# A change to a kernel

A Trainium2 kernel in raw Bass. Each change is traced through the code before it is run; then its result is given, and at the end why.

## The inputs

From the reference program:

~~~python
D_MODEL = 1024
BATCH = 1
SEQ = 256
DEPTH = 2
D_MIX = D_MODEL
ATT_HEADS = 8
ATT_HD = 64
D_ATT = ATT_HEADS * ATT_HD
D_CONV = 256
CONV_GROUPS = 4
CONV_K = 31
D_RNN = 256
RNN_BLOCKS = 4
RNN_BD = D_RNN // RNN_BLOCKS
RNN_CONV_K = 4
RG_C = 8.0
Q_BLOCK = 128
EPS = 1e-6
Q0, Q1 = 0, D_ATT
K0, K1 = Q1, Q1 + D_ATT
V0, V1 = K1, K1 + D_ATT
F0, F1 = V1, V1 + ATT_HEADS
C0, C1 = F1, F1 + 2 * D_CONV
R0, R1 = C1, C1 + D_RNN
G0, G1 = R1, R1 + D_RNN
N_IN = G1
PEER_HEADS = 8
N_KEYS = 128
N_EXPERTS = N_KEYS * N_KEYS
D_KEY = 256
D_HALF = D_KEY // 2
TOPK = 16
TOK_CHUNK = 128
GRID_W = 64
CTX_LEN = 256
N_EVEN = (DEPTH + 1) // 2
N_ODD = DEPTH // 2
MIX_WIDTH = D_MODEL
DA_HEADS = 4
DA_DK = 64
DA_DV = 2 * DA_DK
MLA_HEADS = 4
MLA_NOPE = 128
MLA_ROPE = 64
MLA_V = 128
MLA_Q_LORA = 256
MLA_KV_LORA = 128
EV_IN = 3 * DA_HEADS * 2 * DA_DK + MLA_Q_LORA + MLA_KV_LORA + MLA_ROPE
NA_HEADS = 16
NA_DH = 64
NA_KH = 8
NA_KW = 16
D_FF = -(-8 * D_MODEL // (3 * 256)) * 256
def setup_inputs(seed=0):
    out = dict(first_inputs(seed))
    for name, value in second_inputs(seed + 1).items():
        if name != "x":
            out[name + "_2"] = value
    return out
def setup_inputs(seed=0):
    import zlib
    import numpy as np
    out = dict(_drawn_inputs(seed))
    spreads = {}
    factors = {'norm1_g': 4.226,
     'conv_dw_b': 3.557,
     'conv_ln_g': 5.264,
     'conv_ln_b': 5.631,
     'rg_b_r': 8.0,
     'rg_b_i': 8.0,
     'norm2_g': 4.131,
     'final_g': 5.522,
     'norm_mix_g_2': 3.751,
     'da_q_g_2': 7.094,
     'da_k_g_2': 8.0,
     'da_lq1_2': 64.0,
     'da_lk1_2': 64.0,
     'da_lq2_2': 8.0,
     'da_lk2_2': 8.0,
     'da_out_g_2': 3.143,
     'mla_q_a_g_2': 8.0,
     'mla_kv_a_g_2': 8.0,
     'mla_q_g_2': 8.0,
     'mla_k_g_2': 8.0,
     'mla_kr_g_2': 8.0,
     'na_q_g_2': 8.0,
     'na_k_g_2': 8.0,
     'na_rpb_2': 7.107}
    for name, (base, spread) in spreads.items():
        noise = np.random.default_rng([zlib.crc32(name.encode()), seed]).standard_normal(out[name].shape)
        drawn = base * np.exp(spread * noise) if base else spread * noise
        out[name] = __import__('jax').numpy.asarray(drawn.astype(out[name].dtype))
    for name, factor in factors.items():
        out[name] = (out[name] * factor).astype(out[name].dtype)
    return out
~~~

## The kernel

This version passes the check below. Parts that the changes do not touch are left out, as marked.

~~~python
import math
from contextlib import ExitStack
import numpy as np
import concourse.bass as bass
from concourse import mybir
F32 = mybir.dt.float32
F32R = mybir.dt.float32r
BF16 = mybir.dt.bfloat16
U32 = mybir.dt.uint32
ALU = mybir.AluOpType
ACT = mybir.ActivationFunctionType
AXX = mybir.AxisListType.X
P = 128
# ... lines 14 to 20 left out
PH, TOPK, NKEY = 8, 16, 128
NQ = 4
EQ = NKEY // NQ
BT = T // EQ
R = 8
RAW, SPL = 4, 4
LEAD = 3
MV = 4
FF = 2816
KF = FF // P
NEG = -1e30
EPS = 1e-6
LAM_INIT = 0.2
N_IN, N_OUT, N_WQ = 20, 8, 16
N_EV = 18
VALUE_MM = [0, 1, 2, 5, 8]
N_PEER = 2 * NKEY
# ... lines 38 to 45 stand in the diff
MOD0 = L * N1
SB = [MOD0, MOD0 + PROJ[0] + N_OUT + N_FIN + N_FOUT]
NTILES = SB[1] + PROJ[1] + N_OUT + N_FIN + N_FOUT
MODB = 12
# ... lines 50 to 56 stand in the diff
for _name, _w in ([(f"{n}{l}", w) for l in range(L) for n, w in (
        ("g1_", C), ("g2_", C), ("bf", 1), ("cw", 2 * TAPS), ("cb", 2), ("lg", 2), ("lb", 2),
        ("rw", 2 * RTAPS), ("rb", 2), ("wr", 2 * P), ("wi", 2 * P), ("br", 2), ("bi", 2), ("lam", 2),
        ("wf", C * HEADS), ("mb", N_MOD), ("gm", C), ("gf", C))] +
        [("gfin", C), ("cc", 2 * C), ("daq", 1), ("dak", 1), ("lq", 2), ("lk", 2), ("dao", 1),
         ("mqa", 2), ("mkva", 1), ("mqn", 1), ("mqr", 1), ("mk", 1), ("mkr", 1), ("naq", 1), ("nak", 1),
         ("pick", 2), ("ident", P), ("ones", P), ("half", P), ("rot", P),
         ("mask", P), ("iota", P), ("cos", T), ("sin", T)]):
    CONST[_name] = (_at, _w)
# ... lines 66 to 75 left out
def weight_stream(i):
    out = []
    for l in range(L):
# ... lines 79 to 85 left out
        for kind, q, _ in PHASES:
            out.append((u if kind == "u" else v)[q * EQ:(q + 1) * EQ])
# ... lines 88 to 105 left out
def constants(i):
    c = np.zeros((P, NCONST), np.float32)
    def put(name, a):
        at, w = CONST[name]
        a = np.asarray(a)
        c[:a.shape[0], at:at + w] = a
# ... lines 112 to 178 left out
def key_blocks(i):
    k = np.stack([i["peer_k1"], i["peer_k2"]], 2)
    return np.ascontiguousarray(k.transpose(0, 4, 1, 2, 3).reshape(L, P, 2 * PH * NKEY))
# ... lines 182 to 200 left out
def last(it):
    return isinstance(it, int) and it == EQ // R - 1
def build(nc, wts, mod_d, cst_d, keys_d, mla_d, bias_d, x_d, ctx_d, out_d, stop_after=None):
    ctx = ExitStack()
    with ctx:
# ... lines 206 to 208 left out
        def S(name):
            if name not in sems:
                sems[name] = ctx.enter_context(nc.semaphore(name))
            return sems[name]
# ... lines 213 to 223 left out
        arena = sb("arena", [P, NAR])
        eps = sb("eps", [P, 1])
        zero = sb("zero", [P, P])
        zerob = zero.bitcast(BF16)
        zerow = zerob[:, 0:2 * P].unsqueeze(1).broadcast_to([P, 2, 2 * P])
# ... lines 229 to 234 left out
        bank = [ctx.enter_context(nc.psum_tensor(f"bank{i}", [P, 512], F32)) for i in range(8)]
        XS = slice(T, T2)
        def k(name, a=0, b=None):
            at, w = CONST[name]
            return K[:, at + a:at + (w if b is None else b)]
        top = [0]
        def area(*dims, at=None):
            n = int(np.prod(dims))
            o = top[0] if at is None else at
            top[0] = o + n
            assert o + n <= NAR, (o, n)
            a = arena[:, o:o + n]
            if len(dims) == 2:
                a = a.rearrange("p (a b) -> p a b", a=dims[0])
            if len(dims) == 3:
                a = a.rearrange("p (a b c) -> p a b c", a=dims[0], b=dims[1])
            return a
        GH = [area(EQ, T, at=0), area(EQ, T, at=EQ * T)]
        acc = area(2, 2, 512, at=0)
        top[0] = 0
        cvA, cvG, yconv, cen, sqc = (area(2, T) for _ in range(5))
        ypad, rpad = area(2, T + TAPS - 1), area(2, T + RTAPS - 1)
        gateG, xr, rg, ig, la, aa, th, m2, bx, hs = (area(2, T) for _ in range(10))
        qT, kT = area(4, T), area(4, T)
        vtok = area(2, 512)
        fz = [area(T) for _ in range(6)]
        cum, ncum = area(T), area(T)
        sel = area(HEADS, P)
        sc = [area(3 * P) for _ in range(2)]
        assert top[0] <= 16384
        top[0] = 16384
        mixT = area(C, T)
        hi0 = top[0]
# ... lines 268 to 270 left out
        Pm = [area(3 * P) for _ in range(2)]
        PT = [arena[:, i * 3 * P:(i + 1) * 3 * P] for i in range(2)]
        cT = area(2, HEADS)
        top[0] = 16384
        keysT = area(16, P)
        assert top[0] <= hi0
        qs0 = top[0]
        qs = [area(T) for _ in range(2)]
        w1 = area(P)
        g0 = top[0]
        def half(n):
            return area(n // 2).bitcast(BF16)
        if12h = half(2 * T).rearrange("p (a b) -> p a b", a=2)
        gpart = half(3 * T).rearrange("p (a b) -> p a b", a=3)
        grest = area(T)
        Boh = [half(BT * EQ).rearrange("p (a b c) -> p a b c", b=EQ, c=2) for _ in range(2)]
        Bg = [half(3 * BT * EQ).rearrange("p (d a b c) -> p d a b c", d=3, b=EQ, c=2) for _ in range(2)]
# ... lines 288 to 304 stand in the diff
        assert top[0] <= g0
        raw, vda = area(12, T2, at=0), area(4, 512)
        raw2, vml = area(12, T2), area(4, 512)
        sqg = [area(2, T2) for _ in range(2)]
        top[0] = hi0
        sq2 = area(C, T2)
        gA, gF = area(C, 2), area(C, 2)
        mix2 = sq2
        HA4 = HA[:, :].rearrange("p (a c t) -> p a c t", a=2, c=C)
# ... lines 314 to 319 left out
        mlaw = area(24 * P, at=hi0).rearrange("p (a b) -> p a b", b=P)
        top[0] = hi0 + C * T2 + 4 * C
        AT = [area(4, P) for _ in range(2)]
        sqd = [area(T2) for _ in range(2)]
        rtmp = [sqd[0][:, i * T:(i + 1) * T] for i in range(2)]
        grt32, grr32 = area(32), area(32)
        assert top[0] <= NAR
        Pb = sqg
        hid, sg = area(KF, T2, at=0), [area(T2) for _ in range(2)]
        qN, kN, vN = area(C, T, at=0), area(C, T2), area(4, D)
        NB = 4
        nab = [area(2, T) for _ in range(NB)]
        assert top[0] <= hi0 - 2048
# ... lines 333 to 367 left out
        def slot_value(i, it=0):
            return 16 * (i // RAW + 1) + 16 * (R // RAW) * it
        @block.sync
        def _(sp):
# ... lines 372 to 391 left out
        def _(pe):
            def mm(out, lhsT, rhs, first, last):
                return nc.tensor.matmul(out, lhsT, rhs, start=first, stop=last)
# ... lines 395 to 400 left out
            def norm_sums(name, first, count):
                n = 2 * blocks_of(name)
                if first == 0:
                    mm(bank[7][:, 0:n], zero[:, :], K[:, 0:n], True, False)
                for c in range(first, first + count):
# ... lines 406 to 408 left out
                if first + count == C:
                    mm(bank[7][:, 0:n], zero[:, :], K[:, 0:n], False, True).then_inc(S("norm_ss"), 1)
            def norm_spread(name):
                pe.wait_ge(S("norm_ri"), NORMS.index(name) + 1)
                for tb in range(blocks_of(name)):
                    m = mm(spread_bank(name)[:, tb * P:(tb + 1) * P], rr8[:, 2 * tb:2 * tb + 1].broadcast_to([P, P]), ident, True, True)
# ... lines 415 to 428 left out
            def value_tile(i, j, tts, first, ready=None):
                w = high(i)
                xs = [slice(first + tt * P, first + (tt + 1) * P) for tt in range(tts)]
# ... lines 432 to 450 left out
            def mod_block(l, b):
                if b not in [a for a, _ in MODS]:
# ... lines 453 to 472 left out
            for l in range(L):
# ... lines 474 to 517 left out
                pe.wait_ge(S("mod_out"), 3 * l + 1)
# ... lines 519 to 574 left out
                pe.wait_ge(S("keys_in"), 16 * (l + 1))
                for j in range(N_WQ + 1):
                    if j < N_WQ:
                        if j >= 2:
                            pe.wait_ge(S("qs_ev"), N_WQ * l + j - 1)
                        feature_tile(t0 + N_IN + N_OUT + j, bank[j % 2][:, 0:T], *Hx,
                                     ready=None if j else lambda c: SPLITS[f"n2.{l}"][0] + c // 2 + 1)
                    if j == 1:
                        mod_turn(l, 11)
# ... lines 584 to 599 stand in the diff
                        if kind == "u":
                            pe.wait_ge(S("h_ev"), NKEY * l + q * EQ + s + 1 + R * it)
                            feature_tile(base + s, bank[s % 2][:, 0:T], *Hx, it)
                            return
                        gh, gl = Hh[:, s % MV, 0:T], Hl[:, s % MV, 0:T]
                        w = high(base + s, it)
                        pe.wait_ge(S("mv_lo"), NKEY * l + q * EQ + s + 1 + R * it)
                        for g in (gh, gl):
                            for i in range(4):
                                mm(bank[4 + i][:, :], g[:, (i // 2) * P:(i // 2 + 1) * P], wide(w, i % 2), False, False)
                        w = rest(base + s, it)
                        for i in range(4):
                            m = mm(bank[4 + i][:, :], gh[:, (i // 2) * P:(i // 2 + 1) * P], wide(w, i % 2), False, False)
                        m.then_inc(S("tile_done"), 1)
                    def gate(s, it=0, qb=qb):
                        n = NKEY * l + qb * EQ + s + R * it
                        pe.wait_ge(S("a_ready"), n + 1)
                        pe.wait_ge(S("b_ready"), n + 1)
                        after(pe, S("gm_ev"), n - 1)
                        for i in range(BT):
                            for part in range(3):
                                m = mm(bank[2 + s % 2][:, i * EQ:(i + 1) * EQ], Aoh[s % 2][:, i // 2, :, i % 2],
# ... lines 622 to 628 stand in the diff
                            pe.wait_ge(S("gate_ready"), l + 1)
                            for tt in range(2):
                                for i in range(3):
                                    m = nc.tensor.transpose(bank[2 + tt][:, i * P:(i + 1) * P], gte[:, tt, i, :], ident)
                                m.then_inc(S("gt_mm"), 1)
                        pe.wait_ge(S("gt_ev"), 2 * (l + 1))
                        for i, what in enumerate(GATED_U1):
# ... lines 636 to 642 stand in the diff
                            if qb is not None:
                                gate(s, it)
                            tile(s, it)
                    steps(pe, EQ // R, False, body)
                for i in range(4):
                    m = mm(bank[4 + i][:, :], zerob[:, 0:P], zerow, False, True)
                m.then_inc(S("acc_done"), 1)
                for n in range(4):
# ... lines 651 to 662 left out
            def group_sum(j, first, srcs, ones_, width):
                pe.wait_ge(S("gn_sq"), j + 1)
                if j - first >= 4:
                    pe.wait_ge(S("gn_out"), j - 3)
                for n in range(srcs):
                    m = mm(bank[4 + (j - first) % 4][:, 0:width], ones_, sqg[j % 2][:, n, 0:width], n == 0, n == srcs - 1)
# ... lines 669 to 675 left out
            def token_spread(t, out, ri):
                pe.wait_ge(S("tn_ri"), t + 1)
                for tb in range(4):
                    m = mm(out[:, tb * P:(tb + 1) * P], ri[:, 2 * tb:2 * tb + 1].broadcast_to([P, P]), ident, True, True)
# ... lines 680 to 698 left out
            for l in range(L):
# ... lines 700 to 710 left out
                if l == 0:
# ... lines 712 to 766 left out
                    for n in range(34):
# ... lines 768 to 779 left out
                        if 18 <= n < 22:
                            h = n - 18
                            pe.wait_ge(S("u_exp"), 15)
                            token_sum(G_DA + h, bank[1][:, 8 * h:8 * h + 8], sqd[h % 2].unsqueeze(1), 1)
# ... lines 784 to 866 left out
        def _(act):
            def norm_square(name, x, first, count):
                nc.scalar.activation(squares_of(name)[:, first:first + count, :], x[:, first:first + count, :], ACT.Square)\
                    .then_inc(S("norm_sq"), count)
# ... lines 871 to 883 left out
            def split_high(name, srcs):
                for n, (o, x_) in enumerate(srcs):
# ... lines 886 to 897 left out
            hi(LEAD - 1)
# ... lines 899 to 905 left out
            nc.scalar.activation(col[:, 62:64], bank[6][:, 0:2], ACT.Exp).then_inc(S("lam_exp"), 1)
            act.wait_ge(S("x_in"), 16)
            for l in range(L):
# ... lines 909 to 915 left out
                def evac(i, out, src, func=ACT.Copy, scale=1.0):
                    act.wait_ge(S("tile_done"), l * N1 + i + 1)
                    nc.scalar.activation(out, src, func, scale=scale).then_inc(S("proj_ev"), 1)
                    hi(l * N1 + i + LEAD)
                for i in range(16):
                    b = bank[i % 4][:, 0:T]
                    if i < 2:
                        evac(i, cvA[:, i, :], b)
                        if i == 1:
                            act.wait_ge(S("fz_ready"), l + 1)
                            nc.scalar.activation(fz[1][0:HEADS, :], fz[2][0:HEADS, :], ACT.Exp, scale=-1.0).then_inc(S("fexp"), 1)
                            act.wait_ge(S("lam_abs"), l + 1)
                            nc.scalar.activation(col[:, 2:4], col[:, 0:2], ACT.Exp, scale=-1.0).then_inc(S("lamexp"), 1)
# ... lines 929 to 942 left out
                    if i == 13:
                        act.wait_ge(S("loga"), l + 1)
                        nc.scalar.activation(aa[:, :, :], la[:, :, :], ACT.Exp).then_inc(S("rnn_exp"), 1)
# ... lines 946 to 957 left out
                for n in range(4):
# ... lines 959 to 963 left out
                    hi(l * N1 + 16 + n + LEAD)
# ... lines 965 to 967 left out
                for h in range(HEADS + 2):
                    if h < HEADS:
# ... lines 970 to 974 left out
                        nc.scalar.activation(Pm[h % 2][:, 0:P], sc[h % 2][:, 0:P], ACT.Exp, bias=nm[:, 0:1],
                                             accum_out=sm[:, 0:1])
                        nc.scalar.activation(Pm[h % 2][:, P:], sc[h % 2][:, P:], ACT.Exp, bias=nm[:, 1:2],
# ... lines 978 to 1006 left out
                for m_ in range(N_OUT + 1):
                    if m_ < N_OUT:
                        act.wait_ge(S("tile_done"), l * N1 + N_IN + m_ + 1)
                        hi(l * N1 + N_IN + m_ + LEAD)
# ... lines 1011 to 1015 left out
                mod_evac(l, 11)
                for j in range(N_WQ):
                    act.wait_ge(S("tile_done"), l * N1 + N_IN + N_OUT + j + 1)
                    if j >= 2:
                        act.wait_ge(S("s_mm"), N_WQ * l + j - 1)
                    if j == 0:
                        act.wait_ge(S("h_out"), SPLITS[f"n2.{l}"][1])
                    nc.scalar.copy(qs[j % 2][:, :], bank[j % 2][:, 0:T]).then_inc(S("qs_ev"), 1)
# ... lines 1024 to 1032 stand in the diff
                        act.wait_ge(S("tile_done"), base + s - MV + 1 + R * it)
                        act.wait_ge(S("setup"), 1)
                        nc.scalar.copy(Hh[:, s % MV, 0:T], GH[q % 2][:, bass.ds(it * R + s, 1), :]
                                       .rearrange("p o t -> p (o t)")).then_inc(S("mv_hi"), 1)
                    def following_high(it, s):
                        if last(it) and s == R - 1 and following[0] == "v":
                            act.wait_ge(S("gm_ev"), NKEY * l + (following[1] + 1) * EQ)
                            for s_ in range(2):
                                h_high(s_, 0, following[1], base + EQ)
                    if kind == "v":
                        def body(it, q=q, base=base):
                            for s in range(R):
                                if s + 2 < R or not last(it):
                                    h_high(s + 2, it, q, base)
                                following_high(it, s)
                                hi_next[0] = base + s + LEAD
                                hi(base + s + LEAD, it)
                        steps(act, EQ // R, False, body, True)
                        hi_next[0] = base + EQ + LEAD
                        continue
                    if q >= 2:
# ... lines 1054 to 1059 stand in the diff
                            o = GH[q % 2][:, bass.ds(it * R + s, 1), :].rearrange("p o t -> p (o t)")
                            nc.scalar.activation(o, bank[s % 2][:, 0:T], ACT.Gelu_apprx_tanh).then_inc(S("h_ev"), 1)
                            hi_next[0] = base + s + LEAD
                            hi(base + s + LEAD, it)
                    steps(act, EQ // R, False, body, True)
                    hi_next[0] = base + EQ + LEAD
                if l == L - 1:
                    act.wait_ge(S("ctx_in"), 16)
# ... lines 1068 to 1076 left out
            def squares(j, srcs, width, bufs=2):
                if j >= 2:
                    act.wait_ge(S("gn_ss"), j - 1)
                for n, s_ in enumerate(srcs):
                    m = nc.scalar.activation(sqg[j % 2][:, n, 0:width], s_, ACT.Square)
                m.then_inc(S("gn_sq"), 1)
            def group_root(j, first, count, width):
                act.wait_ge(S("gn_ss"), j + 1)
                b = bank[4 + (j - first) % 4][:, 0:width]
                nc.scalar.activation(b, b, ACT.Sqrt, bias=eps[:, :], scale=1.0 / count).then_inc(S("gn_rt"), 1)
            def token_root(j, count):
                act.wait_ge(S("gn_ss"), G_MLA + j + 1)
                after(act, S("tn_ri"), j - 1)
                nc.scalar.activation(grt8[j % 2], bank[4 + j % 2][:, 0:8], ACT.Sqrt, bias=eps[:, :],
                                     scale=1.0 / count).then_inc(S("gn_rt"), 1)
# ... lines 1092 to 1101 left out
            def norm_shift(l, name, sh):
                for n, (c, s_) in enumerate(pieces_of(name)):
# ... lines 1104 to 1107 left out
            for l in range(L):
# ... lines 1109 to 1124 left out
                if l == 0:
                    srcs = [[raw[:, i, :]] for i in range(8)] + [[raw[:, 8, :], raw[:, 9, :]], [raw[:, 10, :]], [raw[:, 11, :]]]
                    counts = [64] * 8 + [256, 128, 64]
                    for i in range(16):
# ... lines 1129 to 1140 left out
                        hi(b1 + i + LEAD)
# ... lines 1142 to 1155 left out
                    for n in range(34):
                        if n < 32:
# ... lines 1158 to 1163 left out
                            for i in range(2 if hh < 4 else 1):
                                m = nc.scalar.activation(Pb[n % 2][:, i, 0:nk], bank[2 * (n % 2) + i][:, 0:nk], ACT.Exp,
# ... lines 1166 to 1190 left out
                else:
                    for i in range(24):
# ... lines 1193 to 1207 left out
                        hi(b1 + i + LEAD)
                    for n in range(32, 66):
                        if n < 64:
# ... lines 1211 to 1213 left out
                            nc.scalar.activation(Pb[n % 2][:, 0, :], Pb[n % 2][:, 1, :], ACT.Exp, bias=col[:, a0:a0 + 1],
# ... lines 1215 to 1227 left out
                for m_ in range(C + 1):
                    if m_ < C:
                        act.wait_ge(S("tile_done"), b2 + m_ + 1)
                        hi(b2 + m_ + LEAD)
# ... lines 1232 to 1236 left out
                for m_ in range(KF):
# ... lines 1238 to 1241 left out
                    hi(b3 + 2 * m_ + LEAD)
                    act.wait_ge(S("tile_done"), b3 + 2 * m_ + 2)
                    hi(b3 + 2 * m_ + 1 + LEAD)
                b4 = b3 + N_FIN
                act.wait_ge(S("hid"), KF * (l + 1))
                for n in range(KF):
# ... lines 1248 to 1250 left out
                    hi(b4 + n + LEAD)
# ... lines 1252 to 1255 left out
        def _(dve):
            v = nc.vector
            order = [0]
            def link(ins):
                order[0] += 1
                ins.then_inc(S("dve_order"), 1)
                return order[0]
            def seq(ins):
                dve.wait_ge(S("dve_order"), link(ins))
            def mod_add(l, a, b):
                dve.wait_ge(S("mod_tp"), MODB * l + b)
                v.tensor_tensor(modv[l][:, 4 * a:4 * b, :], mturn(a)[:, 8 * a:8 * b].rearrange("p (a b) -> p a b", b=2),
                                k(f"mb{l}", 4 * a, 4 * b).unsqueeze(2).broadcast_to([P, 4 * (b - a), 2]), ALU.add)\
                    .then_inc(S("mod_out"), 1)
            lo_next = [0]
            def lo(upto, it=0):
                while lo_next[0] <= min(upto, (NTILES if stop_after is None else stop_after) - 1):
                    i = lo_next[0]
                    if any(a <= i < b for a, b in POOL_TILES):
                        lo_next[0] += 1
                        continue
                    if any(i == b for _, b in POOL_TILES):
                        dve.wait_ge(S("lo_done"), i)
                    dve.wait_ge(S("hi_done"), i + 1 + R * it)
                    v.tensor_tensor(Wl[:, i % SPL], ring[:, i % RAW], Wh[:, i % SPL], ALU.subtract).then_inc(S("lo_done"), 1)
                    lo_next[0] += 1
            def split_low(name, srcs):
                for n, (o, x_, h_) in enumerate(srcs):
# ... lines 1284 to 1304 left out
            def log1p(u, s1, s2, acc):
                seq(v.tensor_scalar(s1, u, 2.0, None, ALU.add))
# ... lines 1307 to 1310 left out
                for n in (13, 11, 9, 7, 5, 3):
                    seq(v.scalar_tensor_tensor(out=acc, in0=acc, scalar=1.0 / n, in1=s2, op0=ALU.add, op1=ALU.mult))
                seq(v.scalar_tensor_tensor(out=acc, in0=acc, scalar=1.0, in1=s1, op0=ALU.add, op1=ALU.mult))
# ... lines 1314 to 1323 left out
            lo(LEAD - 1)
            dve.wait_ge(S("lam_exp"), 1)
            seq(v.tensor_tensor(nlam[:, :], col[:, 62:63], col[:, 63:64], ALU.subtract))
            seq(v.tensor_scalar(nlam[:, :], nlam[:, :], LAM_INIT, None, ALU.add))
            for l in range(L):
# ... lines 1329 to 1336 left out
                seq(v.tensor_copy(sel[0:HEADS, :, :], ident[0:HEADS, 0:HEADS].unsqueeze(2).broadcast_to([HEADS, HEADS, P])))
                lo(t0 + 1 + LEAD)
                dve.wait_ge(S("f_mm"), l + 1)
                seq(v.tensor_scalar(z, bank[4][0:HEADS, 0:T], k(f"bf{l}")[0:HEADS, :], None, ALU.add))
                v.scalar_tensor_tensor(out=za, in0=z, scalar=-1.0, in1=z, op0=ALU.mult, op1=ALU.max).then_inc(S("fz_ready"), 1)
                lo(t0 + 2 + LEAD)
# ... lines 1343 to 1345 left out
                seq(v.scalar_tensor_tensor(out=z, in0=fz[5][0:HEADS, :], scalar=-2.0, in1=z, op0=ALU.mult, op1=ALU.add))
                seq(v.memset(fz[3][0:HEADS, :], 1.0))
                seq(v.tensor_tensor_scan(cum[0:HEADS, :], fz[3][0:HEADS, :], z, 0.0, ALU.mult, ALU.add))
                v.tensor_scalar(ncum[0:HEADS, :], cum[0:HEADS, :], -1.0, None, ALU.mult).then_inc(S("cum_ready"), 1)
                lo(t0 + 3 + LEAD)
# ... lines 1351 to 1353 left out
                seq(v.scalar_tensor_tensor(out=col[:, 18:20], in0=col[:, 16:18], scalar=2.0, in1=col[:, 18:20],
                                           op0=ALU.mult, op1=ALU.add))
# ... lines 1356 to 1358 left out
                lo(t0 + 5 + LEAD)
                dve.wait_ge(S("proj_ev"), N_EV * l + 6)
                def conv(out, src, taps, w, b, span, last):
                    for j in span:
                        for c in range(2):
                            if j == 0:
                                last[c] = link(v.tensor_scalar(out[:, c, :], src[:, c, 0:T], w[:, c * taps:c * taps + 1],
                                                               b[:, c:c + 1], ALU.mult, ALU.add))
                            else:
                                dve.wait_ge(S("dve_order"), last[c])
                                last[c] = link(v.scalar_tensor_tensor(
                                    out=out[:, c, :], in0=src[:, c, j:j + T], scalar=w[:, c * taps + j:c * taps + j + 1],
                                    in1=out[:, c, :], op0=ALU.mult, op1=ALU.add))
                ends = [0, 0]
                conv(xr, rpad, RTAPS, k(f"rw{l}"), k(f"rb{l}"), range(RTAPS), ends)
                dve.wait_ge(S("dve_order"), ends[1])
# ... lines 1375 to 1377 left out
                def gate_bias(i):
                    dve.wait_ge(S("bc_mm"), 5 * l + i + 2)
                    src = bank[6 - i % 2][:, :].rearrange("p (a b) -> p a b", a=2)
                    mk = k("mask").unsqueeze(1).broadcast_to([P, 2, P])
                    dst = biasT[:, 2 * i:2 * i + 2, :]
                    v.tensor_tensor(dst[:, :, 0:P], src[:, :, 0:P], mk, ALU.add)
                    v.tensor_copy(dst[:, :, P:2 * P], src[:, :, 0:P])
                    v.tensor_tensor(dst[:, :, 2 * P:], src[:, :, P:], mk, ALU.add).then_inc(S("bc_ev"), 1)
                taps(0, 2)
                for i in range(6):
                    lo(lo_next[0])
# ... lines 1389 to 1393 left out
                lo(lo_next[0])
# ... lines 1395 to 1398 left out
                lo(lo_next[0])
                dve.wait_ge(S("rnn_exp"), 2 * l + 2)
                seq(v.tensor_tensor(m2[:, :, :], aa[:, :, :], aa[:, :, :], ALU.mult))
                v.scalar_tensor_tensor(out=m2[:, :, :], in0=m2[:, :, :], scalar=1.0, in1=th[:, :, :],
                                       op0=ALU.add, op1=ALU.mult).then_inc(S("m2_ready"), 1)
                lo(lo_next[0])
                taps(16, 18)
                gate_bias(0)
                lo(lo_next[0])
# ... lines 1408 to 1410 left out
                lo(lo_next[0])
                for c in range(2):
                    n = link(v.tensor_tensor_scan(hs[:, c, :], aa[:, c, :], bx[:, c, :], 0.0, ALU.mult, ALU.add))
                dve.wait_ge(S("dve_order"), n)
                v.tensor_tensor(mixT[:, 6:8, :], hs[:, :, :], gateG[:, :, :], ALU.mult).then_inc(S("rnn_out"), 1)
                lo(t0 + N_IN - 2 + LEAD)
                gate_bias(2)
                lo(t0 + N_IN - 1 + LEAD)
# ... lines 1419 to 1421 left out
                for h in range(HEADS + 1):
                    if h < HEADS:
# ... lines 1424 to 1427 left out
                        v.scalar_tensor_tensor(out=s_[:, 0:P], in0=b[:, 0:P], scalar=cT[:, 0, h:h + 1],
                                               in1=biasT[:, h, 0:P], op0=ALU.add, op1=ALU.add)
                        v.scalar_tensor_tensor(out=s_[:, P:], in0=b[:, P:3 * P], scalar=cT[:, 1, h:h + 1],
                                               in1=biasT[:, h, P:], op0=ALU.add, op1=ALU.add).then_inc(S("att_sc"), 1)
# ... lines 1432 to 1435 left out
                    if h >= 1:
# ... lines 1437 to 1444 left out
                        if g == 6:
                            dve.wait_ge(S("dve_order"), ends[1])
                            dve.nop().then_inc(S("conv_done"), 1)
                        if g == HEADS - 1:
                            dve.wait_ge(S("ln_sum"), l + 1)
                            for c in range(2):
                                m = v.scalar_tensor_tensor(out=cen[:, c, :], in0=bank[0][:, 0:T], scalar=-1.0 / 256,
                                                           in1=yconv[:, c, :], op0=ALU.mult, op1=ALU.add)
# ... lines 1453 to 1461 left out
                for m_ in range(N_OUT):
                    lo(t0 + N_IN + m_ + LEAD)
                    dve.wait_ge(S("tile_done"), l * N1 + N_IN + m_ + 1)
                    v.tensor_tensor(X[:, m_, XS], X[:, m_, XS], bank[m_ % 4][:, 0:T], ALU.add).then_inc(S("op_ev"), 1)
                norm_split(f"n2.{l}", X[:, :, XS], k(f"g2_{l}"))
                def top16(vals, idx, src, scratch):
                    seq(v.max(vals[:, 0:8], src))
                    v.max_index(idx[:, 0:8], vals[:, 0:8], src)
                    seq(v.match_replace(scratch, vals[:, 0:8], src, -3.0e38))
                    seq(v.max(vals[:, 8:16], scratch))
                    return v.max_index(idx[:, 8:16], vals[:, 8:16], scratch)
                for j in range(N_WQ):
                    if j == 2:
                        mod_add(l, *MODS[2])
# ... lines 1476 to 1482 stand in the diff
                                  i12u[:, :, :, :].rearrange("p a b c -> p (a b c)")))
# ... lines 1484 to 1495 stand in the diff
                v.tensor_tensor(svf, svf, ssf.unsqueeze(2).broadcast_to([P, 16, 16]), ALU.subtract).then_inc(S("sv_sub"), 1)
                lo_next[0] = p0 + U_POOL
# ... lines 1498 to 1506 stand in the diff
                ohk = ohb.rearrange("p (h s j) -> p h s j", h=16, s=8)
                oht = ohb.rearrange("p (a j) -> p a j", a=2 * 8 * 8)
                keys = if12.rearrange("p t (h two) s -> p (t h) two s", two=2)
                for side in range(2):
                    seq(v.tensor_copy(keyd, keys[:, :, side, :].unsqueeze(3).broadcast_to([P, 16, 16, 2])))
                    seq(v.tensor_tensor(oh, rankb[:, side, :].rearrange("p (a c) -> p a c", c=2).unsqueeze(2).broadcast_to([P, P, 16, 2]),
                                        iota16.unsqueeze(1).broadcast_to([P, P, 16, 2]), ALU.is_equal))
                    beside()
                    seq(v.tensor_tensor(ohk, ohk, keyd.rearrange("p a b c -> p a (b c)").unsqueeze(2).broadcast_to([P, 16, 8, 32]),
                                        ALU.mult))
                    beside()
                    for w_ in (16, 8, 4):
                        seq(v.tensor_tensor(oht[:, :, 0:w_], oht[:, :, 0:w_], oht[:, :, w_:2 * w_], ALU.add))
                        if w_ == 8:
                            beside()
                    seq(v.tensor_tensor(gte[:, :, 1 + side, :].rearrange("p t (a c) -> p t a c", c=2),
                                        oht[:, :, 0:2].rearrange("p (t a) c -> p t a c", t=2),
                                        oht[:, :, 2:4].rearrange("p (t a) c -> p t a c", t=2), ALU.add))
                    beside()
                dve.wait_ge(S("sv_exp"), l + 1)
                g4 = gte[:, :, 0, :].rearrange("p t (a b) -> p t a b", a=8)
# ... lines 1528 to 1534 stand in the diff
                    v.tensor_copy(if12h[:, :, ts], b[:, P:3 * P].rearrange("p (a b) -> p a b", a=2))
                    seq(v.tensor_copy(gpart[:, 0, ts], b[:, 0:P]))
                    seq(v.tensor_tensor(grest[:, ts], b[:, 0:P], gpart[:, 0, ts], ALU.subtract))
                    seq(v.tensor_copy(gpart[:, 1, ts], grest[:, ts]))
                    seq(v.tensor_tensor(grest[:, ts], grest[:, ts], gpart[:, 1, ts], ALU.subtract))
                    v.tensor_copy(gpart[:, 2, ts], grest[:, ts]).then_inc(S("gt_ev"), 1)
                v.tensor_copy(iotar, k("iota").unsqueeze(2).broadcast_to([P, P, 2])).then_inc(S("iota_half"), 1)
                dve.wait_ge(S("iota_half"), l + 1)
                dve.wait_ge(S("gt_ev"), 2 * (l + 1))
                def spread(it, s, qb):
                    n = NKEY * l + qb * EQ + s + R * it
                    after(dve, S("g_mm"), n - 1)
                    at = bass.ds(it * (R * BT) + s * BT, BT)
                    def pairs(a):
                        return a.rearrange("p (a c) -> p a c", c=2).unsqueeze(2)
                    v.tensor_tensor(Aoh[s % 2], pairs(if12h[:, 0, at]).broadcast_to([P, BT // 2, P, 2]),
                                    iotar.unsqueeze(1).broadcast_to([P, BT // 2, P, 2]), ALU.is_equal)\
                        .then_inc(S("a_ready"), 1)
                    v.tensor_tensor(Boh[s % 2], pairs(if12h[:, 1, at]).broadcast_to([P, BT // 2, EQ, 2]),
                                    iotar[:, qb * EQ:(qb + 1) * EQ, :].unsqueeze(1).broadcast_to([P, BT // 2, EQ, 2]),
                                    ALU.is_equal).then_inc(S("b_hot"), 1)
                    dve.wait_ge(S("b_hot"), n + 1)
                    for part in range(3):
                        m = v.tensor_tensor(Bg[s % 2][:, part], Boh[s % 2],
                                            pairs(gpart[:, part, at]).broadcast_to([P, BT // 2, EQ, 2]), ALU.mult)
                    m.then_inc(S("b_ready"), 1)
                def gated(it, s, qb):
                    n = NKEY * l + qb * EQ + s + R * it
                    dve.wait_ge(S("g_mm"), n + 1)
                    at = bass.ds(it * (R * BT) + s * BT, BT)
                    g = GH[qb % 2][:, :, at]
                    v.tensor_tensor(g, g, bank[2 + s % 2][:, 0:BT * EQ].rearrange("p (t e) -> p e t", t=BT),
                                    ALU.mult).then_inc(S("gm_ev"), 1)
                def h_low(it, s, q):
                    dve.wait_ge(S("mv_hi"), NKEY * l + q * EQ + s + 1 + R * it)
# ... lines 1570 to 1574 left out
                for pi, (kind, q, qb) in enumerate(PHASES):
                    if pi == 0:
                        continue
                    base = p0 + pi * EQ
                    following = PHASES[pi + 1] if pi + 1 < len(PHASES) else (None, 0, None)
                    if qb is not None:
                        dve.wait_ge(S("h_ev"), 2 + NKEY * l + (qb + 1) * EQ)
                    def following_low():
                        if following[0] == "v":
# ... lines 1584 to 1590 stand in the diff
                                gated(0, n, qb)
                                if n + 2 < EQ:
                                    spread(0, n + 2, qb)
# ... lines 1594 to 1600 stand in the diff
                            if kind == "v" and (s + 2 < R or not last(it)):
                                h_low(it, s + 2, q)
                            if qb is not None:
                                gated(it, s, qb)
                                if s + 2 < R or not last(it):
                                    spread(it, s + 2, qb)
                            if last(it) and s + 2 >= R and following[2] is not None:
                                spread(0, s + 2 - R, following[2])
                            if last(it) and s == R - 1:
                                following_low()
                            lo_next[0] = base + s + LEAD
                            lo(base + s + LEAD, it)
                    steps(dve, EQ // R, False, body, True)
                    lo_next[0] = base + EQ + LEAD
# ... lines 1615 to 1617 left out
                for i in range(4):
                    dve.wait_ge(S("acc_tp"), 4 * l + i + 1)
                    v.tensor_tensor(X[:, 2 * i:2 * i + 2, XS], X[:, 2 * i:2 * i + 2, XS],
                                    bank[i][:, :].rearrange("p (a b) -> p a b", a=2), ALU.add).then_inc(S("peer_out"), 1)
                dve.wait_ge(S("peer_out"), 4 * (l + 1))
            def make_gains(l):
                dve.wait_ge(S("mod_out"), 3 * L)
                for dst, chunk, gname in ((gA, 1, f"gm{l}"), (gF, 4, f"gf{l}")):
                    seq(v.tensor_scalar(dst, modv[l][:, chunk * C:(chunk + 1) * C, :], 1.0, None, ALU.add))
                    seq(v.tensor_tensor(dst, dst, k(gname).unsqueeze(2).broadcast_to([P, C, 2]), ALU.mult))
            def norm_scaled(l, name, gains, sh):
                norm_inverse(name)
                pieces = pieces_of(name)
                for n in range(len(pieces) + 2):
# ... lines 1632 to 1637 left out
                    if n >= 2:
# ... lines 1639 to 1641 left out
                        v.scalar_tensor_tensor(out=Hl[:, c, xs], in0=sq2[:, c, xs], scalar=modv[l][:, sh * C + c, s_:s_ + 1],
                                               in1=Hh[:, c, xs], op0=ALU.add, op1=ALU.subtract).then_inc(S("h_out"), 1)
# ... lines 1644 to 1649 left out
            def group_scale(j, first, tiles_, width):
                b = bank[4 + (j - first) % 4][:, 0:width]
# ... lines 1652 to 1661 left out
            def rope(r_):
# ... lines 1663 to 1667 left out
                v.tensor_tensor(t_[:, XS], rtmp[0], rtmp[1], ALU.add).then_inc(S("rope_out"), 1)
# ... lines 1669 to 1675 left out
            def residual(l, m_, b, gate, count):
                for s_ in ((0, 1) if l == 0 else (1,)):
                    xs = slice(s_ * T, (s_ + 1) * T)
                    src = bank[b][:, xs] if l == 0 else bank[b][:, 0:T]
                    m = v.scalar_tensor_tensor(out=X[:, m_, xs], in0=src, scalar=modv[l][:, gate * C + m_, s_:s_ + 1],
                                               in1=X[:, m_, xs], op0=ALU.mult, op1=ALU.add)
                m.then_inc(S("res_ev"), 1)
            for l in range(L):
# ... lines 1684 to 1691 left out
                if l == 0:
# ... lines 1693 to 1695 left out
                    for j in range(11):
                        lo(b1 + min(j + 3, 15) + LEAD)
                        group_scale(j, 0, groups[j], T2)
                    lo(b1 + 15 + LEAD)
# ... lines 1700 to 1748 left out
                else:
                    for j in range(16):
                        lo(b1 + j + 3 + LEAD)
                        group_scale(G_NA + j, G_NA, [(qN[:, j, :], col[:, 67:68]) if j < 8 else (kN[:, j - 8, :], k("nak"))],
                                    T if j < 8 else T2)
                    lo(b1 + 23 + LEAD)
                    for n in range(32, 65):
                        if n < 64:
# ... lines 1757 to 1763 left out
                            v.tensor_tensor(p[:, 1, T:], b[:, T:], nab[h % NB][:, qt, :], ALU.add).then_inc(S("u_sc"), 1)
# ... lines 1765 to 1776 left out
                for m_ in range(C):
                    lo(b2 + m_ + LEAD)
# ... lines 1779 to 1782 left out
                for m_ in range(KF):
                    lo(b3 + 2 * m_ + 1 + LEAD)
# ... lines 1785 to 1788 left out
                for half in range(2):
                    for j in range(KF // 2):
# ... lines 1791 to 1795 left out
                        lo(b4 + n + LEAD)
# ... lines 1797 to 1801 left out
        def _(pool):
            def rests(n):
                a, b = POOL_TILES[n]
                pool.wait_ge(S("lo_done"), a)
                def body(it, count=R):
                    for s in range(count):
# ... lines 1808 to 1847 left out
~~~

## The check

Each version is built for the chip and then run in the instruction-level simulator with its race detector on. The run must end, and the outputs must be finite and agree with the reference within bounds. A version can fail by a data race, a semaphore race, a deadlock, NaN or inf, wrong values, a read of memory that it has not written, or a refusal by the build. The simulator fills memory that was never written with NaN and refuses most reads of bytes that still belong to an earlier tile.

## Change 1, to the kernel above

~~~diff
--- before.py
+++ after.py
@@ -38,8 +38,12 @@
 N1 = N_IN + N_OUT + N_WQ + N_PEER
 PHASES = [("u", 0, None), ("u", 1, 0), ("v", 0, None), ("u", 2, 1), ("v", 1, None),
           ("u", 3, 2), ("v", 2, 3), ("v", 3, None)]
-GATED_U1 = ["g", "g", "t", "g", "t", "g", "t"] * ((EQ - R) // 3)
-GATES_TURN = 4
+GATELESS = 4
+GATED_U1 = (["g", "g", "t"] + ["g", "t"] * 6) * 4
+GATES_TURN = 0
+RECTS = ((0, 2, 16), (2, 2, 8), (4, 4, 4), (8, 8, 1))
+NCAND = sum(a * b for _, a, b in RECTS)
+SCORE_BANKS = (2, 3, 4, 7)
 N_MOD = 48
 N_FIN, N_FOUT = 2 * KF, KF
 PROJ = [16, 24]
@@ -50,7 +54,7 @@
 MODS = [(0, 7), (7, 10), (10, 12)]
 MOD_HEADS = {1: 7, 4: 8, 7: 9}
 MSLOT = 4
-U_POOL = 28
+U_POOL = 22
 POOL_TILES = [(l * N1 + N_IN + N_OUT, l * N1 + N_IN + N_OUT + N_WQ + U_POOL) for l in range(L)]
 CONST = {}
 _at = 0
@@ -288,17 +292,19 @@
         top[0] = g0
         v12, i12, if12 = area(2, 16, 16), area(2, 16, 16), area(2, 16, 16)
         rankf = area(2, 2 * P)
-        cand, cand2 = rankf[:, 0, :], rankf[:, 1, :]
-        rank = area(2, 2 * P)
         sv, ci = area(2, 8, 16), area(2, 8, 16)
         gte = area(2, 3, P)
         ssum = area(2, 8)
+        oh0 = top[0]
         ohb = half(2 * 8 * 16 * 16)
-        top[0] -= 8 * 16 * 16
+        cand, cand2 = area(16, NCAND, at=oh0), area(NCAND)
+        shifts, place, shiftu = area(3, 2 * P, at=oh0), area(2 * P), area(3, 2 * P)
+        shiftu = shiftu.bitcast(U32)
+        assert top[0] <= oh0 + 8 * 16 * 16
+        top[0] = oh0
         Aoh = [half(BT * P).rearrange("p (a b c) -> p a b c", b=P, c=2) for _ in range(2)]
         iotar = half(2 * P).rearrange("p (a b) -> p a b", b=2)
         i12u, ciu = i12.bitcast(U32), ci.bitcast(U32)
-        ranku = rank.bitcast(U32)
         rankb = area(2 * P, at=qs0).bitcast(BF16).rearrange("p (a b) -> p a b", a=2)
         keyd = area(2 * P).bitcast(BF16).rearrange("p (a b c) -> p a b c", a=16, c=2)
         iota16 = area(16).bitcast(BF16).rearrange("p (a c) -> p a c", c=2)
@@ -584,16 +590,13 @@
                     if j >= 1:
                         i = j - 1
                         pe.wait_ge(S("qs_ev"), N_WQ * l + i + 1)
-                        if i >= 2:
-                            pe.wait_ge(S("top_ev"), N_WQ * l + i - 1)
+                        if i >= 4:
+                            pe.wait_ge(S("top_ev"), N_WQ * l + i - 3)
                         for tt in range(2):
-                            m = mm(bank[2 + i % 2][:, tt * P:(tt + 1) * P], qs[i % 2][:, tt * P:(tt + 1) * P],
+                            m = mm(bank[SCORE_BANKS[i % 4]][:, tt * P:(tt + 1) * P], qs[i % 2][:, tt * P:(tt + 1) * P],
                                    keysT[:, i, :], True, True)
                         m.then_inc(S("s_mm"), 1)
                 p0 = t0 + N_IN + N_OUT + N_WQ
-                pe.wait_ge(S("mod_out"), 3 * l + 3)
-                for i in range(4):
-                    mm(bank[4 + i][:, :], zerob[:, 0:P], zerow, True, False)
                 for pi, (kind, q, qb) in enumerate(PHASES):
                     base = p0 + pi * EQ
                     def tile(s, it=0, kind=kind, q=q, base=base):
@@ -622,7 +625,7 @@
                                        Bg[s % 2][:, part, i // 2, :, i % 2], part == 0, part == 2)
                         m.then_inc(S("g_mm"), 1)
                     if pi == 1:
-                        for s in range(R):
+                        for s in range(GATELESS):
                             tile(s)
                             if s != GATES_TURN:
                                 continue
@@ -636,7 +639,10 @@
                             if what == "g":
                                 gate(GATED_U1[:i].count("g"))
                             else:
-                                tile(R + GATED_U1[:i].count("t"))
+                                tile(GATELESS + GATED_U1[:i].count("t"))
+                        pe.wait_ge(S("mod_out"), 3 * l + 3)
+                        for i in range(4):
+                            mm(bank[4 + i][:, :], zerob[:, 0:P], zerow, True, False)
                         continue
                     def body(it, tile=tile, gate=gate, qb=qb):
                         for s in range(R):
@@ -1024,9 +1030,6 @@
                     hi(l * N1 + N_IN + N_OUT + j + LEAD)
                 p0 = l * N1 + N_IN + N_OUT + N_WQ
                 for pi, (kind, q, qb) in enumerate(PHASES):
-                    if pi == 1:
-                        act.wait_ge(S("sv_sub"), l + 1)
-                        nc.scalar.activation(gte[:, :, 0, :], sv.rearrange("p t a b -> p t (a b)"), ACT.Exp).then_inc(S("sv_exp"), 1)
                     base = p0 + pi * EQ
                     following = PHASES[pi + 1] if pi + 1 < len(PHASES) else (None, 0, None)
                     def h_high(s, it, q, base):
@@ -1054,6 +1057,10 @@
                         act.wait_ge(S("tile_done"), p0 + (PHASES.index(("v", q - 2, None)) + 1) * EQ)
                     def body(it, q=q, base=base):
                         for s in range(R):
+                            if q == 0 and last(it) and s == 4:
+                                act.wait_ge(S("sv_sub"), l + 1)
+                                nc.scalar.activation(gte[:, :, 0, :], sv.rearrange("p t a b -> p t (a b)"), ACT.Exp)\
+                                    .then_inc(S("sv_exp"), 1)
                             following_high(it, s)
                             act.wait_ge(S("tile_done"), base + s + 1 + R * it)
                             act.wait_ge(S("const_in"), 16)
@@ -1476,7 +1483,7 @@
                     lo(t0 + N_IN + N_OUT + j + LEAD)
                     dve.wait_ge(S("s_mm"), N_WQ * l + j + 1)
                     for tt in range(2):
-                        n = link(top16(v12[:, tt, j, :], i12u[:, tt, j, :], bank[2 + j % 2][:, tt * P:(tt + 1) * P], w1[:, :]))
+                        n = link(top16(v12[:, tt, j, :], i12u[:, tt, j, :], bank[SCORE_BANKS[j % 4]][:, tt * P:(tt + 1) * P], w1[:, :]))
                         dve.wait_ge(S("dve_order"), n)
                     dve.nop().then_inc(S("top_ev"), 1)
                 seq(v.tensor_copy(if12[:, :, :, :].rearrange("p a b c -> p (a b c)"),
@@ -1484,12 +1491,17 @@
                 p0 = t0 + N_IN + N_OUT + N_WQ
                 def beside():
                     lo(lo_next[0])
+                first, second = (v12.rearrange("p t (h two) s -> p (t h) two s", two=2)[:, :, side, :] for side in range(2))
+                at = 0
+                for i0, ni, nj in RECTS:
+                    n = link(v.tensor_tensor(cand[:, :, at:at + ni * nj].rearrange("p l (i j) -> p l i j", i=ni),
+                                             first[:, :, i0:i0 + ni].unsqueeze(3).broadcast_to([P, 16, ni, nj]),
+                                             second[:, :, 0:nj].unsqueeze(2).broadcast_to([P, 16, ni, nj]), ALU.add))
+                    at += ni * nj
+                dve.wait_ge(S("dve_order"), n)
                 for tt in range(2):
                     for h in range(PH):
-                        seq(v.tensor_tensor(cand.rearrange("p (a b) -> p a b", a=16),
-                                            v12[:, tt, 2 * h, :].unsqueeze(2).broadcast_to([P, 16, 16]),
-                                            v12[:, tt, 2 * h + 1, :].unsqueeze(1).broadcast_to([P, 16, 16]), ALU.add))
-                        seq(top16(sv[:, tt, h, :], ciu[:, tt, h, :], cand, cand2))
+                        seq(top16(sv[:, tt, h, :], ciu[:, tt, h, :], cand[:, PH * tt + h, :], cand2))
                 svf = sv.rearrange("p t a b -> p (t a) b")
                 ssf = ssum.rearrange("p t a -> p (t a)")
                 seq(v.tensor_copy(ssf.unsqueeze(2), svf[:, :, 0:1]))
@@ -1498,9 +1510,24 @@
                 beside()
                 v.tensor_copy(iota16, k("iota", 0, 16).unsqueeze(2).broadcast_to([P, 16, 2]))
                 cf = ciu.rearrange("p t a b -> p (t a b)")
-                v.tensor_scalar(ranku[:, 0, :], cf, 4, None, ALU.logical_shift_right)
-                seq(v.tensor_scalar(ranku[:, 1, :], cf, 15, None, ALU.bitwise_and))
-                seq(v.tensor_copy(rankf, ranku))
+                v.tensor_copy(place, cf)
+                v.tensor_scalar(shiftu[:, 0, :], cf, 4, None, ALU.logical_shift_right)
+                v.tensor_scalar(shiftu[:, 1, :], cf, 3, None, ALU.logical_shift_right)
+                seq(v.tensor_scalar(shiftu[:, 2, :], cf, 2, None, ALU.logical_shift_right))
+                seq(v.tensor_copy(shifts, shiftu))
+                def below(out, in0, scalar, in1, op0, op1):
+                    return v.scalar_tensor_tensor(out=out, in0=in0, scalar=scalar, in1=in1, op0=op0, op1=op1)
+                row, column = rankf[:, 0, :], rankf[:, 1, :]
+                seq(below(shifts[:, 0, :], shifts[:, 1, :], -2.0, shifts[:, 0, :], ALU.add, ALU.max))
+                seq(below(shifts[:, 0, :], shifts[:, 2, :], -8.0, shifts[:, 0, :], ALU.add, ALU.max))
+                seq(below(row, place, -56.0, shifts[:, 0, :], ALU.add, ALU.max))
+                beside()
+                for n, width in enumerate((16.0, 8.0, 4.0)):
+                    below(shifts[:, n, :], row, -width, place, ALU.mult, ALU.add)
+                seq(below(place, row, -1.0, place, ALU.mult, ALU.add))
+                seq(below(shifts[:, 0, :], shifts[:, 1, :], -16.0, shifts[:, 0, :], ALU.add, ALU.max))
+                seq(below(shifts[:, 0, :], shifts[:, 2, :], -32.0, shifts[:, 0, :], ALU.add, ALU.max))
+                seq(below(column, place, -56.0, shifts[:, 0, :], ALU.add, ALU.max))
                 seq(v.tensor_copy(rankb, rankf))
                 beside()
                 oh = ohb.rearrange("p (a j c) -> p a j c", j=16, c=2)
@@ -1528,7 +1555,7 @@
                 seq(v.tensor_reduce(ssum, g4, AXX, ALU.add))
                 seq(v.reciprocal(ssum, ssum))
                 v.tensor_tensor(g4, g4, ssum.unsqueeze(3).broadcast_to([P, 2, 8, 16]), ALU.mult).then_inc(S("gate_ready"), 1)
-                lo(p0 + EQ + R - 1)
+                lo(p0 + EQ + GATELESS - 1)
                 for tt in range(2):
                     dve.wait_ge(S("gt_mm"), 2 * l + tt + 1)
                     ts, b = slice(tt * P, (tt + 1) * P), bank[2 + tt]
@@ -1584,7 +1611,7 @@
                             for s_ in range(2):
                                 h_low(0, s_, following[1])
                     if pi == 1:
-                        lo(base + R - 1 + LEAD)
+                        lo(base + GATELESS - 1 + LEAD)
                         for i, what in enumerate(GATED_U1):
                             n = GATED_U1[:i].count("g")
                             if what == "g":
@@ -1594,7 +1621,7 @@
                                 if n + 1 == EQ:
                                     following_low()
                             else:
-                                lo(base + R + GATED_U1[:i].count("t") + LEAD)
+                                lo(base + GATELESS + GATED_U1[:i].count("t") + LEAD)
                         continue
                     def body(it, kind=kind, q=q, qb=qb, base=base):
                         for s in range(R):
~~~

### Trace

1. The diff, in order.
- Constants: `GATELESS = 4`, a new `GATED_U1`, `GATES_TURN` 4 to 0, `RECTS`, `NCAND`, `SCORE_BANKS = (2, 3, 4, 7)`, `U_POOL` 28 to 22 (moves the end of `POOL_TILES`).
- Layout: `rank`/`ranku` go; `cand`, `cand2`, `shifts`, `place`, `shiftu` are laid over `ohb`.
- PE: scores rotate over four banks; the `top_ev` wait changes; zeroing of banks 4..7 and its `mod_out` wait move to the end of phase 1; `GATELESS` replaces `R` there.
- ACT: the `sv_exp` exponential moves into phase 0, last trip, `s == 4`.
- DVE: reads by `SCORE_BANKS`; builds candidates in four instructions; decodes the index by shifts and maxima; one more `beside()`; `lo` bounds use `GATELESS`.

2. Counts. `GATED_U1` has 2+6 = 8 gates and 1+6 = 7 tiles per block, times 4: 32 gates and 28 tiles. With `GATELESS` that is 4+28 = 32 tiles = `EQ`, 32 gates = `EQ`. `NCAND` = 32+16+16+8 = 72.

3. Do 72 candidates contain the top 16? Pair (i, j) of sorted lists can rank only if (i+1)(j+1) <= 16. Row 0 needs 16 columns, row 1 needs 8, row 2 five, row 3 four, row 4 three, rows 5..7 two, rows 8..15 one. The rectangles give 16, 16, 8, 8, 4, 4, 1. All are covered.

4. Does the decode return the right pair? The row is max(p>>4, (p>>3)-2, (p>>2)-8, p-56).
- p=0: 0. p=31: max(1,1,-1) = 1. p=40: max(2,3,2) = 3. p=52: max(3,4,5,-4) = 5. p=63: max(3,5,7,7) = 7. p=64: 8. p=71: 15.
- The column is max(p-16r, p-8r-16, p-4r-32, p-r-56). p=31, r=1: 15. p=47, r=3: 7. p=52, r=5: max(-28,-4,0,-9) = 0. p=63, r=7: 3. p=71, r=15: 0.
`below` computes (in0 op0 scalar) op1 in1, which is these formulas. The values are exact in fp32.

5. Space over `ohb`. `half(4096)` is 2048 words. `cand` is 1152, `cand2` ends at 1224; `shifts` 768, `place` to 1024, `shiftu` to 1792. The assert holds and `top[0] = oh0` returns to where the old subtraction left it. Before `oh0` come v12, i12, if12 (1536), rankf to 2048, sv and ci to 2560, gte to 3328, ssum to 3344. The later `if12h`, `gpart`, `grest`, `Boh`, `Bg` sum to 256+384+256+256+768 = 1920 from g0, so they cannot reach sv or gte now that `rank` is gone.

6. Is an overlay overwritten while in use? `cand` is last read by the final `seq(top16(...))`; `shiftu` and `place` are written afterwards. `oh` is written only after `column` and `rankb` have each been waited for. `Aoh` and `iotar` come after the one-hot sums. Every one of these writers is on DVE behind a `dve_order` wait.

7. Same-engine hazards in the decode. The three `below(shifts[:, n, :], row, -width, place...)` are unlinked, then `place` is rewritten in place. Does that overwrite a value still to be read? The Trainium skill's VectorE page gives the queue as strict FIFO, with the next op starting only once the pipe has emptied; its warning about stale data is for a read after a write, and whether the unwaited overwrite of `place` is accepted is left open here. The read-after-write cases here (`row`, `place`, then the maxima over `shifts`) each have a `seq` in between, and the last unlinked writer of `shifts` is followed by the waited write of `place`.

8. Operands of the candidate add. The output view is [P,16,ni,nj] with inner step 1; `first` and `second` merge (t h), since stride 256 = 8*32. `top16` gets 72 contiguous fp32 values and a [P,72] scratch. Shifts keep U32 in and out. These are legal forms.

9. Score banks. For i=4, PE waits `top_ev` >= 16l+1, the increment after DVE finished j=0, the previous user of bank 2. For i=15: >= 16l+12, j=11 finished, bank 7. The index matches on both sides. First use: bank 7 held norm sums, but the norm is consumed before the H pieces that query tile 0 waits for. Bank 4 is first written at i=2.

10. Could modulation turns use bank 4 or 7? `mod_turn(l, 11)` is issued at j == 1 and DVE reads `mturn(a)` at j == 2, while PE no longer waits for `top_ev` at i=2 or i=3. If that turn lay in bank 4 or 7, nothing printed would order it. The definition of `mturn` is in left-out lines. The choice of 2, 3, 4, 7, skipping 5 and 6, fits modulation living in those two, but this cannot be settled here.

11. Moved zeroing. `start=True` on banks 4..7 now follows all of phase 1. The first accumulating matmul is phase 2 (`"v", 0`), later on the same queue. Phases 0 and 1 use banks 0..3 for tiles, gates and transposes. DVE's last reads of banks 4 and 7 precede `gate_ready`, which PE has awaited, and `mod_out` is still awaited.

12. Deadlock around `sv_exp`. Pool covers p0..p0+21. DVE sets `lo_next` to p0+22 after `sv_sub`, then eleven `beside()` calls (1, the new one, 1, and 4 per side) cover p0+22..p0+32. ACT reaches s=28 having issued high parts through p0+30. It waits for `sv_sub`, which DVE signalled before any `beside`, so no cycle there. The high part of p0+31 follows evacuation of 28, and of p0+32 follows 29; PE needs low parts 28 and 29, issued before. DVE then gets `sv_exp`.

13. Is `sv_exp` emitted once? `last(it)` needs an integer it of 3, as `following_high` in the same body already uses; `q == 0` restricts it to phase 0. One increment per layer, against `l + 1`.

14. Phase 1. DVE signals `gate_ready`, then `lo(p0+35)`. That needs high 35, after evacuation of tile 32, which PE runs before its `gate_ready` wait (`s == 0`). PE transposes, then tiles 33..35 whose low parts exist; `gt_ev` then comes from DVE. DVE's `h_ev` bound of 34 needs tile 31. Then `lo(base+6)` needs evacuation of tile base+3, done ungated.

15. Gated loop. First trips: gates 0 and 1, tile 4; DVE then needs high base+7, following evacuation of tile 4, whose low part is at most base+6. Middle, tile 18: low 21 is awaited after gates PE has passed. Last: gate 31, tile 31, low base+34, exactly ACT's final high part. The next phase starts at base+35.

16. Pool count: 16+22 = 38 = 4*8+6, where before 44 = 5*8+4. A remainder existed already and `body` takes `count`; its call is left out. DVE's handover waits `lo_done` at p0+22, matching.

17. Forecast: index arithmetic, overlays, rotation and handovers all close. The riskiest new access is the score write to bank 4 or 7 without a wait at i=2 and 3; bank 7 closes against the norm by the `ready` wait, and against the modulation turn only by the left-out bank choice. A pass is expected, with a data race the leading alternative.

Verdict before the run: it passes the check (chance of passing: 78 in 100).

### Result

The version passed the check. It also gave the right result on a Trainium2 chip.

## Why change 1 passed

A near version failed with a data race:

~~~text
RaceCondition: Single-core race (core 0)
READ(arena) without proper synchronization with prior op WRITE(arena) which is DVE instruction #520, but this READ is only synchronized with DVE instructions through #516.
Prior Instruction I-24579 : DVE TensorScalarPtr out=[dt.uint32@arena_set+23440:[[24976, 128], [1, 256]]] in=[dt.uint32@arena_set+21376:[[24976, 128], [1, 256]], 4] op0=AluOpType.logical_shift_right reverse0=False op1=AluOpType.bypass reverse1=False apply_transpose=False is_tensor_scalar_addr=False is_scalar_tensor_tensor=False is_tensor_tensor_scan=False negate_second_output=False 
[cut]
~~~

From that version to this one:

~~~diff
--- before.py
+++ after.py
@@ -1511,7 +1511,8 @@
                 v.tensor_copy(iota16, k("iota", 0, 16).unsqueeze(2).broadcast_to([P, 16, 2]))
                 cf = ciu.rearrange("p t a b -> p (t a b)")
-                for n, bits in enumerate((4, 3, 2)):
-                    v.tensor_scalar(shiftu[:, n, :], cf, bits, None, ALU.logical_shift_right)
                 v.tensor_copy(place, cf)
+                v.tensor_scalar(shiftu[:, 0, :], cf, 4, None, ALU.logical_shift_right)
+                v.tensor_scalar(shiftu[:, 1, :], cf, 3, None, ALU.logical_shift_right)
+                seq(v.tensor_scalar(shiftu[:, 2, :], cf, 2, None, ALU.logical_shift_right))
                 seq(v.tensor_copy(shifts, shiftu))
                 def below(out, in0, scalar, in1, op0, op1):
~~~

The fragile place is the DVE cast `seq(v.tensor_copy(shifts, shiftu))`, which reads three slices that the shifts have just written. `seq` waits after its own instruction, so it does not protect the cast from its predecessors. The passing code links the last shift: `seq(v.tensor_scalar(shiftu[:, 2, :], cf, 2, ...))`. The cast starts only after that increment, and the run accepts this as covering the two unlinked shifts before it on the same queue.

The near version left all three shifts and `v.tensor_copy(place, cf)` unlinked. Its message names the write as the shift by 4, DVE #520, with the read synchronized only through #516. The offsets fit: `ci` starts 2304 words after `g0` and `shiftu` 4368, and 23440 - 21376 = 2064. The reader is cut off; in the printed lines the cast is the first instruction after the shifts that reads `shiftu`.

The rule is in the message and in the Trainium skill's VectorE page: the DRAIN does not make a same-engine read-after-write safe. `place`, now first and unlinked, also lies before the awaited shift.

The rest holds: the rectangles contain every pair that can rank, the decode inverts them, and `top_ev` at `i - 3` guards the fourth-previous score bank.

The trace in hindsight. Step 7 misquotes its source: the strict FIFO queue is stated on the PSUM and TensorE pages, and the VectorE page adds that a next op that is not held starts before the pipe has emptied. Step 7 named the right hazard, but it listed only `row`, `place` and the maxima over `shifts`. The cast's read of `shiftu`, the pair that raced in the near version, was not tested, so the real risk was closed only in part. Steps 3 to 5, 9 and 12 recount correctly: 72 candidates, 1792 words of overlay, eleven `beside()` calls. Step 10 rested on the left-out `mturn`; the pass settles that the checker finds no race there in this version. Step 16 left the call of `body` open in left-out lines; the run ended with right values.

To carry over. When a DVE stage is split into several unlinked writes feeding one read, check that the last writer, or a later DVE write before that read, is itself awaited, or that an explicit drain stands between; a `seq` on the reader orders only what follows it.
